# Sparse MoE combine: load the first tile with one DMA, and zero the scratch tile on ScalarE in place of the VectorE memset and the warm-up activation

A Trainium2 kernel in Tile, reviewed for correctness before it was run.

## The reference

~~~python
import numpy as np
def setup_inputs():
    batch, seq, hidden, n_experts, k = 16, 1024, 512, 8, 2
    return {
        "expert_outputs": np.random.randn(batch, seq, k, hidden).astype(np.float32),
        "combine_weights": np.random.randn(batch, seq, k).astype(np.float32),
    }
def reference(expert_outputs: np.ndarray, combine_weights: np.ndarray) -> np.ndarray:
    weights = combine_weights[..., np.newaxis]
    return np.sum(expert_outputs * weights, axis=2).astype(np.float32)
import numpy as _np_drawn
_drawn = setup_inputs
def setup_inputs():
    _np_drawn.random.seed(221528362)
    return _drawn()
~~~

## The kernel before

This version passed the check below.

~~~python
from contextlib import ExitStack
import concourse.bass as bass
import concourse.tile as tile
from concourse import bass_utils, mybir
from concourse._compat import with_exitstack
@with_exitstack
def tile_moe_combine_sparse_kernel(
    ctx: ExitStack,
    tc: tile.TileContext,
    expert_outputs: bass.AP,
    combine_weights: bass.AP,
    out: bass.AP,
):
    nc = tc.nc
    b, s, k, h = expert_outputs.shape
    assert k == 2
    n = b * s
    P = nc.NUM_PARTITIONS
    per = n // P
    assert per * P == n
    ROOM = [13, 13, 12, 13]
    ROOMS = len(ROOM)
    SITE = [sum(ROOM[:i]) for i in range(ROOMS)]
    TILES = [13, 13, 12, 13, 13, 13, 12, 13, 13, 13]
    FIRST = [2, 11, 13, 12, 13]
    STORES = [[0], [1], [2], [3], [4], [5], [6], [7, 8], [9]]
    WHOLE = [0, 1, 2, 3, 4, 5, 6, 7]
    MIXED = [8]
    ALONE = 3
    FREE = {9: 0}
    LAST = 13
    assert all(c <= ROOM[g % ROOMS] for g, c in enumerate(TILES))
    assert sum(TILES) == per and [g for st in STORES for g in st] == list(range(len(TILES)))
    main = per - LAST
    starts = [sum(TILES[:g]) for g in range(len(TILES))]
    def rows(x):
        first = x[0 : P * main, :].rearrange("(p t) f -> p t f", p=P)
        second = x[P * main : n, :].rearrange("(p t) f -> p t f", p=P)
        return lambda t, c: first[:, t : t + c, :] if t < main else second[:, t - main : t - main + c, :]
    flat = out.rearrange("b s h -> (b s) h")
    eo = rows(expert_outputs.rearrange("b s k h -> (b s) (k h)"))
    cw = rows(combine_weights.rearrange("b s k -> (b s) k"))
    o = rows(flat)
    dt = mybir.dt.float32
    mult = mybir.AluOpType.mult
    add = mybir.AluOpType.add
    copy = mybir.ActivationFunctionType.Copy
    pool = ctx.enter_context(tc.tile_pool(name="all", bufs=1))
    et = pool.tile([P, sum(ROOM), k * h], dt)
    halves = et.rearrange("p j (k h) -> p (j k) h", k=k)
    wt = pool.tile([P, per * k], dt)
    wk = wt.rearrange("p (t k) -> p t k", k=k)
    zt = pool.tile([16, 128], dt)
    warm = pool.tile([P, 1], dt)
    def place(t):
        g = max(g for g in range(len(TILES)) if starts[g] <= t)
        return SITE[g % ROOMS] + t - starts[g]
    def load(t, c, **kw):
        at = place(t)
        assert place(t + c - 1) == at + c - 1
        nc.sync.dma_start(out=et[:, at : at + c], in_=eo(t, c), **kw)
    def weights(q, t, c):
        q.dma_start(out=wk[:, t : t + c, :], in_=cw(t, c))
    def combine(g, base):
        at, c, t0 = SITE[g % ROOMS], TILES[g], starts[g]
        if g in WHOLE or g in MIXED:
            room = halves[:, k * at : k * (at + c), :]
            x0, x1 = et[:, at : at + c, 0:h], et[:, at : at + c, h : 2 * h]
            if g in WHOLE:
                wb = wt[:, k * t0 : k * (t0 + c)].unsqueeze(2).to_broadcast([P, k * c, h])
                nc.vector.tensor_tensor(out=room, in0=room, in1=wb, op=mult)
            else:
                for i in range(ALONE, c):
                    x = et[:, at + i, 0:h]
                    nc.scalar.activation(out=x, in_=x, func=copy, scale=wt[:, k * (t0 + i) : k * (t0 + i) + 1])
                w1 = wk[:, t0 : t0 + c, 1:2].to_broadcast([P, c, h])
                nc.vector.tensor_tensor(out=x1, in0=x1, in1=w1, op=mult)
                w0 = wk[:, t0 : t0 + ALONE, 0:1].to_broadcast([P, ALONE, h])
                nc.vector.tensor_tensor(out=x0[:, 0:ALONE], in0=x0[:, 0:ALONE], in1=w0, op=mult)
            nc.vector.tensor_tensor(out=halves[:, base : base + c, :], in0=x0, in1=x1, op=add)
            return
        for i in range(c):
            t = k * (t0 + i)
            x0, x1 = halves[:, k * (at + i), :], halves[:, k * (at + i) + 1, :]
            nc.scalar.activation(out=x0, in_=x0, func=copy, scale=wt[:, t : t + 1])
            nc.vector.scalar_tensor_tensor(
                out=halves[:, base + i, :], in0=x1, scalar=wt[:, t + 1 : t + 2], in1=x0, op0=mult, op1=add
            )
    with tc.manual_schedule():
        nc.vector.memset(zt, 0.0)
        ahead = flat[0 : P * main, :].rearrange("(q t) h -> q (t h)", q=16)
        nc.scalar.dma_start(out=ahead[:, 0:128], in_=zt)
        weights(nc.scalar, 0, main)
        for half in (slice(0, P // 2), slice(P // 2, P)):
            nc.scalar.dma_start(out=wk[half, main:per, :], in_=cw(main, per - main)[half])
        nc.scalar.activation(out=warm, in_=nc.const_aps.tensor(1.0, (P, 1), dt), func=copy)
        t = 0
        for i, c in enumerate(FIRST):
            load(t, c, **({"max_dma_last_dim": k * h * 4} if i == 0 else {}))
            t += c
        assert t == sum(TILES[:ROOMS])
        for j, st in enumerate(STORES):
            room = FREE.get(st[0], st[0] % ROOMS)
            base, c = SITE[room] * k, 0
            for g in st:
                combine(g, base + c)
                c += TILES[g]
            assert c <= k * ROOM[room]
            q = nc.sync if j in (7, 8) else nc.scalar
            q.dma_start(out=o(starts[st[0]], c), in_=halves[:, base : base + c, :])
            for g in st:
                if g + ROOMS < len(TILES):
                    load(starts[g + ROOMS], TILES[g + ROOMS])
_INS = ['expert_outputs', 'combine_weights']
_OUTS = [((16, 1024, 512), 'float32')]
def kernel(**inputs):
    import numpy as _np
    import concourse.bacc as _bacc
    import concourse.tile as _tile
    from concourse import mybir as _mybir
    from concourse.bass_utils import run_bass_kernel_spmd as _run
    nc = _bacc.Bacc("TRN2", target_bir_lowering=False, num_devices=1)
    arrays, args = {}, []
    for name in _INS:
        a = _np.ascontiguousarray(inputs[name])
        if a.dtype.kind in "iu":
            a = a.astype(_np.int64)
        arrays[f"in_{name}_dram"] = a
        args.append(nc.dram_tensor(f"in_{name}_dram", a.shape, _mybir.dt.from_np(a.dtype), kind="ExternalInput").ap())
    for i, (shape, dtype) in enumerate(_OUTS):
        dt = _mybir.dt.from_np(_np.dtype(dtype))
        args.append(nc.dram_tensor(f"out_{i}_dram", shape, dt, kind="ExternalOutput").ap())
    with _tile.TileContext(nc) as tc:
        tile_moe_combine_sparse_kernel(tc, *args)
    r = _run(nc, [arrays], core_ids=[0])
    got = tuple(r.results[0][f"out_{i}_dram"] for i in range(len(_OUTS)))
    return got[0]
~~~

## The change

The kernel multiplies each pair of expert rows by its weights and adds them, streaming ten tiles through four rooms of one resident SBUF buffer. The change simplifies the start. The first tile arrives in one 13-row load instead of a 2-row and an 11-row load, and the special descriptor limit goes away. The zero tile for the early write to `out` is now made by a ScalarE copy of a constant, which also does the work of the removed `warm` activation.

~~~diff
--- before.py
+++ after.py
@@ -21,9 +21,9 @@
     ROOM = [13, 13, 12, 13]
     ROOMS = len(ROOM)
     SITE = [sum(ROOM[:i]) for i in range(ROOMS)]
     TILES = [13, 13, 12, 13, 13, 13, 12, 13, 13, 13]
-    FIRST = [2, 11, 13, 12, 13]
+    FIRST = [13, 13, 12, 13]
     STORES = [[0], [1], [2], [3], [4], [5], [6], [7, 8], [9]]
     WHOLE = [0, 1, 2, 3, 4, 5, 6, 7]
     MIXED = [8]
     ALONE = 3
@@ -50,16 +50,15 @@
     halves = et.rearrange("p j (k h) -> p (j k) h", k=k)
     wt = pool.tile([P, per * k], dt)
     wk = wt.rearrange("p (t k) -> p t k", k=k)
     zt = pool.tile([16, 128], dt)
-    warm = pool.tile([P, 1], dt)
     def place(t):
         g = max(g for g in range(len(TILES)) if starts[g] <= t)
         return SITE[g % ROOMS] + t - starts[g]
-    def load(t, c, **kw):
+    def load(t, c):
         at = place(t)
         assert place(t + c - 1) == at + c - 1
-        nc.sync.dma_start(out=et[:, at : at + c], in_=eo(t, c), **kw)
+        nc.sync.dma_start(out=et[:, at : at + c], in_=eo(t, c))
     def weights(q, t, c):
         q.dma_start(out=wk[:, t : t + c, :], in_=cw(t, c))
     def combine(g, base):
         at, c, t0 = SITE[g % ROOMS], TILES[g], starts[g]
@@ -86,18 +85,17 @@
             nc.vector.scalar_tensor_tensor(
                 out=halves[:, base + i, :], in0=x1, scalar=wt[:, t + 1 : t + 2], in1=x0, op0=mult, op1=add
             )
     with tc.manual_schedule():
-        nc.vector.memset(zt, 0.0)
+        nc.scalar.activation(out=zt, in_=nc.const_aps.tensor(0.0, (16, 128), dt), func=copy)
         ahead = flat[0 : P * main, :].rearrange("(q t) h -> q (t h)", q=16)
         nc.scalar.dma_start(out=ahead[:, 0:128], in_=zt)
         weights(nc.scalar, 0, main)
         for half in (slice(0, P // 2), slice(P // 2, P)):
             nc.scalar.dma_start(out=wk[half, main:per, :], in_=cw(main, per - main)[half])
-        nc.scalar.activation(out=warm, in_=nc.const_aps.tensor(1.0, (P, 1), dt), func=copy)
         t = 0
-        for i, c in enumerate(FIRST):
-            load(t, c, **({"max_dma_last_dim": k * h * 4} if i == 0 else {}))
+        for c in FIRST:
+            load(t, c)
             t += c
         assert t == sum(TILES[:ROOMS])
         for j, st in enumerate(STORES):
             room = FREE.get(st[0], st[0] % ROOMS)
~~~

## The check

The check is the build for the chip, then a run in the instruction-level simulator with its race detector on. The run must end, and the outputs must be finite and agree with the reference within bounds. The ways it can end:

A. it passes
B. a data race: two accesses to the same memory (SBUF, PSUM or DRAM) that nothing orders
C. a semaphore race: a wait that different increments can meet, or an increment or clear that is not ordered with a wait and can change what the wait sees
D. deadlock or hang: instructions wait on each other for ever, whether the build finds the cycle, the simulator stops, or the run times out
E. NaN or inf turns up in an output or on the way
F. wrong values: finite, but they differ from the reference by more than the check allows
G. a read of memory that was never written or still holds another tile's data, or an access out of bounds
H. the build refuses the kernel: no space, an operand or instruction that the hardware rules do not allow, or a check of the builder such as low-precision accumulation
I. the chip stops the program with an error

## The review, before the run

The diff touches only the prologue. The combine arithmetic, the stores and the refills are unchanged, so the question is whether they relied on anything the prologue did.

**`zt`: writer, reader and order.** The writer is now `nc.scalar.activation(out=zt, in_=nc.const_aps.tensor(0.0, (16, 128), dt), func=copy)`. The reader is `nc.scalar.dma_start(out=ahead[:, 0:128], in_=zt)`, issued from the same engine. Queue order does not make ScalarE's output visible to a DMA, so a completion wait is needed. `zt` is a pool tile, so its write and read are tracked and the wait is generated. All 16×128 elements are written before they are read, and nothing rewrites `zt`.

**The constant operand.** The old code already read `const_aps.tensor(1.0, (P, 1), dt)` on ScalarE, with no wait through any engine that fills constants. The constants must therefore be ready before the body starts, and moving a read to ScalarE's first instruction does not change that. What is new is the value 0.0 and the shape (16, 128), a free-dim broadcast from partition 0. The call takes a shape, and fp32 zero is an ordinary constant. This is the place that deserves the least trust, because the page shows only the (P, 1) use. A refusal there would come at build time.

**`ahead` against the first store (DRAM write after write).** `main` is 115, so `ahead` has 16 groups of 14720/16 = 920 rows. Its writes hit rows 920q, which are p = 8q, t = 0. The store of tile 0 overwrites exactly those rows, so a late zero write would corrupt the output. Both DMAs are still issued from `nc.scalar`, in the same order and on the same tensor. The ordering that satisfied the detector before cannot have come from `memset`, `warm` or the split load, since none of them waits for the zero DMA to complete. It remains.

**Loads.** `FIRST = [13, 13, 12, 13]` sums to 51, which equals `sum(TILES[:4])`, so the assert holds. The starts are 0, 13, 26 and 38, placed at 0, 13, 26 and 38. In each case `place(t + c - 1) == at + c - 1`. Tile 0 is now one transfer of 13×4096 = 53,248 bytes per partition. Tile 1 already used that shape with the default descriptor setting, so dropping `max_dma_last_dim` enters no new territory. No caller still passes `**kw`.

**DMA count and semaphores.** There are 1 zero write, 3 weight loads, 10 tile loads and 9 stores. That is 23 DMAs, against 24 before. The rotation over DMA semaphores shifts by one after the first loads. Reuse of a semaphore by a later DMA already occurred in the old version, and the generated waits handle it. Every wait points to earlier work in the schedule, so the shift cannot make a cycle.

**Reuse of rooms.** The store of tile g reads the first half of its room before the load of tile g+4 overwrites the room, and both are accesses to `et`. Stores 7/8 write 26 half-rows into room 3, which holds 2×13. Tile 9 writes into room 0 after tile 8 is consumed. None of this is edited.

**In-place add.** Output row i lands on half-row i while the inputs come from 2i and 2i+1, so writes stay behind reads. Unchanged.

**Weights.** `wk` is filled for t 0..114 by one DMA and for 115..127 by two partition halves. Every weight is written before its tracked reader. Unchanged.

**Space.** `et` takes 208,896 bytes per partition, `wt` 1,024 and `zt` 512, for a total of 210,432. The Trainium skill's SBUF page gives about 208 KiB usable, or 212,992 bytes. Removing `warm` only frees space.

**Activation table.** The first ACTIVATE is still a Copy. The skill's ScalarE page says that copy is in every table set, so losing `warm` affects timing at most.

**Numerics.** The fp32 operations, operands and order are the same. `out` is fully covered: `TILES` sums to 128 = `per`, over 128 partitions.

Chances: A 94%, B 1.5%, C 0.5%, D 1%, E 0.3%, F 0.5%, G 0.7%, H 1.3%, I 0.2%.

Forecast: A.

## The result

The version passed the check. It also gave the right result on a Trainium2 chip.

## Which parts matter

Each of these was run through the same check:

- the change without its part at lines 25 to 25 (from `FIRST = [2, 11, 13, 12, 13]`) of the kernel before: passed the check
- the change without its part at lines 58 to 61 (from `def load(t, c, **kw):`) of the kernel before: passed the check
- the change without its part at lines 90 to 90 (from `nc.vector.memset(zt, 0.0)`) of the kernel before: passed the check

## Why

The version passed the check. Three runs, each with one part of the change left out, passed as well, so the rest of the change did not depend on any of those three parts.

**`zt`.** The ScalarE copy writes all 16×128 elements. The next instruction, `nc.scalar.dma_start(out=ahead[:, 0:128], in_=zt)`, reads the same 16×128. `zt` is a pool tile, so Tile records the write and the read and places a wait between them. Program order on the scalar queue alone would not show that the copy had finished. The run that kept `nc.vector.memset(zt, 0.0)` has its writer on another engine and passed too, which fits an order drawn from the tile and not from the engine. A copy into only some columns of `zt`, with the DMA unchanged, would have left bytes the DMA reads unwritten, and the simulator fills such bytes with NaN (not run).

**The constant.** `nc.const_aps.tensor(0.0, (16, 128), dt)` is new; the old code used value 1.0 with shape `(P, 1)`. The build accepted it and the output was right. That shows the operand is legal and readable this early. Its value of zero is not seen in the result, because tile 0's store later covers every byte of `out` that `zt` wrote.

**The early write to `out`.** `main` is 115, so each of the 16 groups in `ahead` holds 920 rows and starts at `p = 8q`, `t = 0`. Tile 0's store, `q.dma_start(out=o(starts[st[0]], c), ...)`, writes the same rows, 128 columns of which the zeros cover. The final values are right only if the zeros land first. The code issues the zero write first, and the race detector reported nothing. A zero write moved after that store would leave zeros in the first 128 columns of 16 rows (not run).

**The loads.** `FIRST = [13, 13, 12, 13]` sums to 51, equal to `sum(TILES[:ROOMS])`, so `assert t == sum(TILES[:ROOMS])` holds. Starts 0, 13, 26 and 38 equal the entries of `SITE`, so each load fills one room. The run with `FIRST = [2, 11, 13, 12, 13]` kept, and with no descriptor limit passed, also passed. That run shows that the split did not need the limit, and the changed version shows that the split was not needed for correctness. A shorter list, such as one without the last 13, would stop at that assert when the kernel is built (not run).

**Reuse of rooms.** For tiles 0 to 7 the add writes `halves[:, base : base + c, :]` in the tile's own room, so output row i goes to half-row i while its inputs are half-rows 2i and 2i+1. A write never reaches an input not yet read. The refill `load(starts[g + ROOMS], TILES[g + ROOMS])` comes after the store in program order, and both touch `et`, so Tile makes the refill wait. None of these lines changed.

**Removal of `warm`.** It was written and never read, so no later value depended on it. The new zeroing copy uses the same function on the same engine. Putting `warm` back alone was not run.

**What is not settled.** No printed wait shows what orders the two writes to `out`. It may be an edge that Tile draws on the DRAM tensor or some other wait. The passes show that an order acceptable to the detector exists, not which one. Nor do these runs show any effect on speed.

## On a chip

The result states that this version also gave the right output on a Trainium2 chip, so values are covered there as far as that run goes. The Trainium skill's DMA page ("DMA: Bandwidth & Descriptors") says that two DMAs through the same engine are not ordered without a wait on the first one's completion. One right run on the chip does not show that such a wait is there.

## The review in hindsight

The forecast of A was right. The deciding step was to limit the question to the prologue and test each removed item for something the rest relied on: `memset`, `warm` and the split load supply no wait on the zero DMA, so the order between `ahead` and tile 0's store could not have been lost with them. The run that kept `nc.vector.memset(zt, 0.0)` and the run that kept the five-part `FIRST` agree with this.

There are two real weaknesses. The review calls the constant "a free-dim broadcast from partition 0", and nothing printed describes how `const_aps.tensor` builds its pattern. On the DRAM order it argues only that "It remains": the argument carries over from the passing version and never names the edge. That suffices for a change that leaves both statements in place, but it would not suffice for a new kernel.

Marking the constant as the least trusted place was fair, since no line of the version before used a constant of that shape or value. It built and ran.

## What to carry to other kernels

When a change moves the writer of a small scratch tile to another engine, check that the new write covers every byte the DMA reads, and that the tile is one the framework tracks. When setup work is removed, ask for each item whether any later access was ordered only through it. When a first load is merged, recount the pieces against the room sizes and the assert. A write to an output that a later store overwrites needs its order kept, because two DMA writes on one queue are not ordered by the queue.
